# A change to a kernel

A Trainium2 kernel in Tile. Each change is traced through the code before it is run; then its result is given, and at the end why.

## The inputs

From the reference program:

~~~python
D_MODEL = 1024
BATCH = 1
SEQ = 512
DEPTH = 1
D_PLE = 256
HEAD_DIM = 64
ROPE_DIM = HEAD_DIM // 4
ROPE_THETA = 500000.0
N_HEADS_A = 8
N_HEADS_B = 8
WIDTH_A = N_HEADS_A * HEAD_DIM
WIDTH_B = N_HEADS_B * HEAD_DIM
N_IDX_HEADS = 8
IDX_DIM = 64
TOPK_MAX = 256
Q_BLOCK = 128
EPS = 1e-6
NEG = -1e30
SPLITS = (WIDTH_A, HEAD_DIM, HEAD_DIM, WIDTH_A,
          N_IDX_HEADS * IDX_DIM, IDX_DIM, N_IDX_HEADS,
          WIDTH_B, WIDTH_B, WIDTH_B, N_HEADS_B, WIDTH_B)
D_IN = sum(SPLITS)
ROPE_THETA_2 = 10000.0
BLOCK = 128
SWA_HEADS = 8
SWA_KV_HEADS = 2
SWA_GROUP = SWA_HEADS // SWA_KV_HEADS
WINDOW = 128
MLA_HEADS = 8
MLA_NOPE_DIM = 64
MLA_ROPE_DIM = 32
MLA_V_DIM = 64
MLA_QK_DIM = MLA_NOPE_DIM + MLA_ROPE_DIM
Q_LORA_RANK = 384
KV_LORA_RANK = 256
D_FF = -(-8 * D_MODEL // (3 * 256)) * 256
IN_WIDTH = int(sum(IN_SIZES))
IN_OFFSETS = [int(v) for v in np.cumsum(IN_SIZES)[:-1]]
_drawn_inputs = setup_inputs
def setup_inputs(seed=0):
    out = dict(first_inputs(seed))
    for name, value in second_inputs(seed + 1).items():
        if name != "x":
            out[name + "_2"] = value
    return out
def setup_inputs(seed=0):
    import zlib
    import numpy as np
    out = dict(_drawn_inputs(seed))
    spreads = {}
    factors = {'g_post': 4.427,
     'g_ple': 4.707,
     'mix_norm_g_2': 8.0,
     'swa_sinks_2': 182.463,
     'q_norm_g_2': 8.0,
     'kv_norm_g_2': 8.0,
     'ffn_norm_g_2': 5.708,
     'final_norm_g_2': 23.931}
    for name, (base, spread) in spreads.items():
        noise = np.random.default_rng([zlib.crc32(name.encode()), seed]).standard_normal(out[name].shape)
        drawn = base * np.exp(spread * noise) if base else spread * noise
        out[name] = __import__('jax').numpy.asarray(drawn.astype(out[name].dtype))
    for name, factor in factors.items():
        out[name] = (out[name] * factor).astype(out[name].dtype)
    return out
~~~

## The kernel

This version passes the check below. Parts that the changes do not touch are left out, as marked.

~~~python
import itertools
from contextlib import ExitStack, contextmanager
import numpy as np
import concourse.bass as bass
import concourse.tile as tile
from concourse import mybir
from concourse._compat import with_exitstack
from concourse.masks import make_identity
F32 = mybir.dt.float32
FR = mybir.dt.float32r
AF = mybir.ActivationFunctionType
OP = mybir.AluOpType
PSUM = bass.MemoryType.PSUM
S = 512
D = 1024
NB = 4
# ... lines 17 to 22 left out
def two_blocks_kernel(
# ... lines 24 to 27 left out
    w_ukv_2, w_o_swa_2, w_o_mla_2, w_out_2, ffn_norm_g_2, w_gate_2, w_up_2, w_down_2,
    final_norm_g_2, rope_tab, out,
):
    nc = tc.nc
    pool = ctx.enter_context(tc.tile_pool(name="sb", bufs=1))
    psum = ctx.enter_context(tc.tile_pool(name="ps", bufs=1, space=PSUM))
    def unit(name, tag, shape=None, dt=FR):
        return pool.tile(shape or [128, 8, 512], dt, name=name, tag=tag)
    def q4(name, shape=None, dt=F32):
        return pool.tile(shape or [128, 1024], dt, name=name, tag="q4", bufs=2)
    def p2(name, shape=None, dt=F32):
        return pool.tile(shape or [128, 512], dt, name=name, tag="p2", bufs=6)
    def att_tile():
        return pool.tile([128, 512], F32, name="att", tag="att", bufs=1)
    def small(name, n=1, bufs=6):
        return pool.tile([128, n], F32, name=name, tag=f"s{n}_{bufs}", bufs=bufs)
    def mm_bank():
        return psum.tile([128, 512], F32, name="mm", tag="mm", bufs=3)
    def t_bank(name="T"):
        return psum.tile([128, 4, 128], F32, name=name, tag="T", bufs=2)
    def s_bank(name="S"):
        return psum.tile([128, 512], F32, name=name, tag="S", bufs=2)
    def av_bank(name="AV"):
        return psum.tile([128, 512], F32, name=name, tag="AV", bufs=1)
    def blk(i):
        return slice(i * 128, (i + 1) * 128)
# ... lines 54 to 60 left out
    PGO, Q2O = "all", "wait"
    AHEAD = 2
    LATE = {"mla": 3, "pg1": 16, "q2": 8, "o21": 10}
# ... lines 64 to 67 left out
    ident = pool.tile([128, 128], F32, name="ident", tag="ident")
    make_identity(nc, ident)
# ... lines 70 to 75 left out
    ropes = {0: pool.tile([128, NB, 16], F32, name="rope0", tag="rope")}
    xs = unit("xs", "U3", [128, NB, 1024], F32)
    xv = x.rearrange("(b p) d -> p b d", p=128)
    def g_bcast(g, n=1024):
        t = q4("gb")
        nc.sync.dma_start(t[:, :n], bass.AP(tensor=g.tensor, offset=g.offset, ap=[[0, 128], [1, n]]))
        return t
    specs = {
# ... lines 84 to 103 left out
        "e1": ([(w_ple, 512, 512, 0)], 2),
        "pg0": ([(w_ple_gate, 0, 512, 0)], 8),
        "pg1": ([(w_ple_gate, 512, 512, 0)], 8),
        "q2": ([(w_in_2, 0, 512, 0)], 8),
        "kv2": ([(w_in_2, 512, 256, 0)], 8),
        "ql": ([(w_in_2, 768, 384, 0)], 8),
        "kvl": ([(w_in_2, 1152, 288, 0)], 8),
        "ga0": ([(w_in_2, 1440, 512, 0)], 8),
        "ga1": ([(w_in_2, 1952, 512, 0)], 8),
        "gb0": ([(w_in_2, 2464, 512, 0)], 8),
        "gb1": ([(w_in_2, 2976, 512, 0)], 8),
        "uq0": ([(w_uq_2, 0, 192, 0)], 3),
        "ukv0": ([(w_ukv_2, 0, 256, 0)], 2),
        "os0": ([(w_o_swa_2, 0, 256, 0)], 4),
        "uq1": ([(w_uq_2, 192, 192, 0)], 3),
        "ukv1": ([(w_ukv_2, 256, 256, 0)], 2),
        "os1": ([(w_o_swa_2, 256, 256, 0)], 4),
        "uq2": ([(w_uq_2, 384, 192, 0)], 3),
        "ukv2": ([(w_ukv_2, 512, 256, 0)], 2),
        "os2": ([(w_o_swa_2, 512, 256, 0)], 4),
        "uq3": ([(w_uq_2, 576, 192, 0)], 3),
        "ukv3": ([(w_ukv_2, 768, 256, 0)], 2),
        "os3": ([(w_o_swa_2, 768, 256, 0)], 4),
        "om0": ([(w_o_mla_2, 0, 512, 0)], 4),
        "om1": ([(w_o_mla_2, 512, 512, 0)], 4),
# ... lines 129 to 152 stand in the diff
                nc.sync.dma_start(
                    raw[:, :, at:at + n],
                    w[k0 * 128:(k0 + nk) * 128, c0:c0 + n].rearrange("(k p) c -> p k c", p=128))
            raws.append(raw)
    def convert_to(i):
        while len(ws) <= min(i, len(stream) - 1):
            load_to(len(ws))
            pieces, k0, nk, ncols = stream[len(ws)]
            raw = raws[len(ws)]
            hi, lo = [pool.tile([128, 1024], FR, name=t, tag=t, bufs=4)[:, :nk * ncols].rearrange(
                "p (k c) -> p k c", c=ncols) for t in ("wh", "wl")]
            cut = (nk + 1) // 2 if fine[0] else nk
            for js in [slice(j, min(nk, j + cut)) for j in range(0, nk, cut)]:
                nc.scalar.copy(hi[:, js], raw[:, js])
                mark[0] = nc.vector.tensor_sub(lo[:, js], raw[:, js], hi[:, js].bitcast(F32)).ins
            ws.append((hi, lo))
    def used(i):
        spent.add(i)
        while upto[0] in spent:
            upto[0] += 1
        convert_to(upto[0] + 3)
        load_to(upto[0] + 5)
    side = []
    mark = [None]
    def side_task():
        with tc.issue_after(mark[0]):
            side.pop(0)()
    late, done, ordered_ = [], set(), [False]
    def tick(n=1):
        for e in late:
            e[0] -= n
        due = [e for e in late if e[0] <= 0]
        late[:] = [e for e in late if e[0] > 0]
        for e in due:
            e[1]()
    def product(name, act, evac, tok, order="mid", parts=4, ready=None):
        pieces, nkc = specs[name]
        ncols = sum(q[2] for q in pieces)
        f0 = first_of[name]
        step = 1024 // ncols
        ng = -(-nkc // step)
        if order == "mid":
            blocks = [[g] for g in range(ng)]
        elif order == "head":
            blocks = [list(range(min(2, ng)))] + [[g] for g in range(2, ng)]
        elif order == "tail":
            blocks = [[g] for g in range(ng - min(2, ng))] + [list(range(ng - min(2, ng), ng))]
        else:
            blocks = [list(range(ng))]
        seq = []
        for b in blocks:
            kcs = [kc for g in b for kc in range(g * step, min(nkc, g * step + step))]
            seq += [(t, 0, S, kc) for t in range(parts) for kc in kcs]
        if ready:
            seq = [(t, 0, S, kc) for kc in range(nkc) for t in range(parts)]
        if order == "wait":
            cut = min(nkc, 2 * step)
            seq = ([(t, 0, S, kc) for t in range(FIRST) for kc in range(cut)]
                   + [(t, 0, S, kc) for t in range(FIRST) for kc in range(cut, nkc)]
                   + [(t, 0, S, kc) for t in range(FIRST, parts) for kc in range(nkc)])
        if order == "half":
            cut = min(nkc, 2 * step)
            seq = ([(t, 0, S // 2, kc) for t in range(parts) for kc in range(cut)]
                   + [(t, 0, S // 2, kc) for t in range(parts) for kc in range(cut, nkc)]
                   + [(t, S // 2, S // 2, kc) for t in range(parts) for kc in range(nkc)])
        end_of = {kc // step: i for i, (_, _, _, kc) in enumerate(seq)}
        ps = {}
        for i, (t, n0, nn, kc) in enumerate(seq):
            while ready and not ready(kc):
                yield 0
            if t not in ps:
                spare = t == 3 and (ready or order != "all" or ordered_[0] and not fine[0])
                ps[t] = s_bank("mm") if spare else mm_bank()
            g, j = divmod(kc, step)
            convert_to(f0 + g)
            wh, wl = ws[f0 + g]
            ah, al = act(kc)
            if tok:
                o = ps[t][:, :ncols]
                ops = [(ah[:, blk(t)], wh[:, j]), (ah[:, blk(t)], wl[:, j]), (al[:, blk(t)], wh[:, j])]
            else:
                c = slice(t * 128, (t + 1) * 128)
# ... lines 235 to 237 left out
            last = kc == nkc - 1 and n0 + nn == S
            for k, (x_, m) in enumerate(ops):
                nc.tensor.matmul(o, x_, m, start=kc == 0 and k == 0 and n0 == 0, stop=last and k == 2)
            if end_of[g] == i:
                used(f0 + g)
            if last:
                rest = evac(t, ps[t][:, :ncols] if tok else ps[t])
                if rest and ordered_[0]:
                    late.append([LATE[name] if name in LATE else LATE["mla"], rest])
                elif rest:
                    rest()
            yield ncols / 512 if tok else nn / 512
            tick(ncols / 512 if tok else nn / 512)
        late.append([max([e[0] for e in late], default=0), lambda: done.add(name)])
        tick(0)
    def run(gen, every=0):
        for i, _ in enumerate(gen):
            if every and side and i % every == every - 1:
                side_task()
        tick(1e9)
    @contextmanager
    def ordered():
        ordered_[0] = True
        with tc.manual_schedule(engines={mybir.EngineType.PE}):
            yield
            tick(1e9)
        ordered_[0] = False
    def weave(a, b, share=1.0):
        owed, price = {a: 0.0, b: 0.0}, {a: 1.0, b: share}
        while owed:
            for g in sorted(owed, key=owed.get):
# ... lines 269 to 272 left out
                if c:
                    owed[g] += c * price[g]
                    yield c
                    break
            else:
                yield 0
    def taker(*gens):
        g = itertools.chain(*gens)
        owed = [0.0]
        def take(n):
            owed[0] += n
            while owed[0] > 0:
                c = next(g, None)
                if not c:
                    tick(1e9)
# ... lines 288 to 292 left out
    def interleave(steps, take, every=0):
        fine[0] = True
        end = max(t + p[1] + p[2] for t, (_, p) in enumerate(steps))
        with ordered():
            for t in range(end + 1):
                per, _, _, fr = steps[min(t, len(steps) - 1)][1]
# ... lines 299 to 304 left out
                for u, (st, p) in enumerate(steps):
                    if u + p[1] + p[2] == t:
                        st.values()
                for u, (st, p) in enumerate(steps):
# ... lines 309 to 317 left out
    def pair_act(hh, hl):
        return lambda kc: (hh[:, kc, :], hl[:, kc, :])
    def split(hi, lo, src, scale=None):
        if scale is None:
            nc.scalar.copy(hi, src)
            nc.vector.tensor_sub(lo, src, hi.bitcast(F32))
        else:
            nc.scalar.activation(hi, src, AF.Copy, scale=scale)
            nc.vector.scalar_tensor_tensor(lo, src, scale, hi.bitcast(F32), op0=OP.mult, op1=OP.subtract)
    def rstd(ss, n, f=1.0):
        v = small("var")
        nc.gpsimd.tensor_scalar(v, ss, f / n, EPS, op0=OP.mult, op1=OP.add)
        r = small("rstd")
        nc.gpsimd.tensor_tensor(r, v, mhalf, op=OP.pow)
        return r
    def rstd2(ss, n, f=1.0):
        v = small("var")
        nc.gpsimd.tensor_scalar(v, ss[:, 0:1], 1.0 / n, EPS / (f * f), op0=OP.mult, op1=OP.add)
        nc.gpsimd.tensor_scalar(v, ss[:, 1:2], 1.0 / n, v, op0=OP.mult, op1=OP.add)
        r = small("rstd")
        nc.gpsimd.tensor_tensor(r, v, mhalf, op=OP.pow)
        return r
    def sum_sq(src, ss, n=512):
        j = p2("junk")
        nc.scalar.activation(j[:, :n], src, AF.Square, accum_out=ss)
    def to_T(src, n, hh, hl, tb):
        for c in range(0, n, 4):
            m = min(4, n - c)
            T = t_bank()
            for i in range(m):
                nc.tensor.transpose(T[:, i, :], src[:, blk(c + i)], ident)
            split(hh[:, c:c + m, blk(tb)], hl[:, c:c + m, blk(tb)], T[:, :m, :])
    def norm_T(xt, gb, hh, hl, tb):
        xn = q4("xn")
        ss = small("ss")
        nc.scalar.activation(xn, xt, AF.Square, accum_out=ss)
        r = rstd(ss, D)
        nc.vector.scalar_tensor_tensor(xn, xt, r, gb, op0=OP.mult, op1=OP.mult)
        return lambda: to_T(xn, 8, hh, hl, tb)
    def rope_into(dst, src, c0, half, tb, heads, tmp=None):
        rope = ropes[0 if c0 == 0 else 1]
        c = c0 if c0 == 0 else c0 - 16
        cos = rope[:, tb, c:c + half][:, None, :].to_broadcast([128, heads, half])
        sin = rope[:, tb, c + half:c + 2 * half][:, None, :].to_broadcast([128, heads, half])
        n = heads * half
        t = p2("ropet", [128, 512]) if tmp is None else tmp
        a = [t[:, i * n:(i + 1) * n].rearrange("p (h d) -> p h d", d=half) for i in range(2)]
        nc.vector.tensor_mul(a[0], src[:, :, half:2 * half], sin)
        nc.vector.tensor_mul(a[1], src[:, :, 0:half], sin)
        nc.vector.tensor_mul(dst[:, :, 0:half], src[:, :, 0:half], cos)
        nc.vector.tensor_mul(dst[:, :, half:2 * half], src[:, :, half:2 * half], cos)
        nc.vector.tensor_sub(dst[:, :, 0:half], dst[:, :, 0:half], a[0])
        nc.vector.tensor_add(dst[:, :, half:2 * half], dst[:, :, half:2 * half], a[1])
    def q_stack(qs, T, tb, scale=None):
        for o in range(2):
            a, b = (slice(0, 64), slice(64, 128)) if o == 0 else (slice(64, 128), slice(0, 64))
            q_half(qs[a, o::2, blk(tb)], qs[b, o::2, blk(tb)], T[a], scale)
    def q_half(hi, lo, src, scale):
        if scale is None:
            nc.scalar.copy(hi, src)
        else:
            nc.scalar.activation(hi, src, AF.Copy, scale=scale)
        nc.vector.scalar_tensor_tensor(lo, src, 1.0 if scale is None else scale, hi.bitcast(F32),
                                       op0=OP.mult, op1=OP.subtract)
    def softmax_step(Sb, n, mask, sink=None, cq=None):
        P = p2("P")
        nm = small("nm")
        mark[0] = nc.vector.tensor_tensor_reduce(P[:, :n], Sb[:, :n], mask, op0=OP.add, op1=OP.min, scale=1.0,
                                                 scalar=3e38 if sink is None else sink[0], accum_out=nm).ins
        bias = nm
        if cq is not None:
            bias = small("bias")
            nc.gpsimd.tensor_scalar(bias, nm, cq, cq, op0=OP.subtract, op1=OP.add)
        rs = small("rs")
        nc.scalar.activation(P[:, :n], P[:, :n], AF.Exp, bias=bias, scale=-1.0, accum_out=rs)
        if sink is not None:
            es = small("es")
# ... lines 395 to 403 left out
    class Step:
        def __init__(self, scores, turn, values):
            self.scores, self.turn, self.values = scores, turn, values
    class Head:
        def __init__(self, h, qk, v, pair, mask_of, soft, keys, groups, pt_tiles, value_plan, needs=frozenset()):
            self.needs = needs
            self.h, self.qk, self.v, self.pair = h, qk, v, pair
            self.P, self.pt, self.av = {}, {}, None
            self.steps = []
            for qb in range(NB):
                self.steps.append(Step(
                    lambda take, qb=qb: self.do_scores(take, qb, keys(qb), mask_of, soft),
                    lambda qb=qb: self.do_turn(qb, keys(qb), groups, pt_tiles),
                    lambda qb=qb: self.do_values(qb, groups, value_plan)))
# ... lines 418 to 424 left out
        def do_turn(self, qb, keys, groups, pt_tiles):
# ... lines 426 to 428 left out
            ph, pl, place = self.pt[g]
            P = self.P.pop(qb)
            T = t_bank()
# ... lines 432 to 435 left out
        def do_values(self, qb, groups, value_plan):
# ... lines 437 to 441 left out
            ph, pl, _ = self.pt.pop(g)
# ... lines 443 to 450 left out
    class Pair:
        def __init__(self, then):
            self.then, self.att = then, None
# ... lines 454 to 476 left out
    def window_tiles(g):
        ph, pl = q4("ph", [128, 4, 256], FR), q4("pl", [128, 4, 256], FR)
        def place(qb, T):
            k0 = max(0, qb - 1)
            return [(lambda t, kb=kb: t[:, kb, blk(qb - kb)], T[:, kb - k0, :]) for kb in range(k0, qb + 1)]
# ... lines 482 to 489 left out
    def silu_gate(dst, ps):
        th = p2("th")
        nc.scalar.activation(th, ps, AF.Tanh, scale=0.5)
        nc.vector.scalar_tensor_tensor(dst, th, 1.0, ps, op0=OP.add, op1=OP.mult)
    hh, hl = unit("hh", "U0"), unit("hl", "U1")
    ss0 = pool.tile([128, 2], F32, name="ss0", tag="ss0")
    halves = [slice(0, 512), slice(512, 1024)]
    fine[0] = True
    for tb in range(NB):
# ... lines 499 to 507 left out
    for i, c in enumerate(halves):
        xn = p2("xn")
        nc.vector.scalar_tensor_tensor(xn, xs[:, 0, c], r, gb[:, c], op0=OP.mult, op1=OP.mult)
        to_T(xn, 4, hh[:, 4 * i:4 * i + 4], hl[:, 4 * i:4 * i + 4], 0)
    for tb in range(1, NB):
# ... lines 513 to 519 left out
    nc.sync.dma_start(bfb, bass.AP(tensor=b_forget.tensor, offset=b_forget.offset, ap=[[0, 128], [1, 8]]))
    def ev_misc(tb, ps):
# ... lines 522 to 528 left out
        T = t_bank()
# ... lines 530 to 538 left out
    def ev_rope_q(qs, scale):
        def f(tb, ps):
# ... lines 541 to 545 left out
            T = t_bank()
# ... lines 547 to 559 left out
    ft = p2("lf")
# ... lines 561 to 579 left out
    for tb in range(1, NB):
# ... lines 581 to 589 left out
    T = t_bank()
    for tb in range(NB):
# ... lines 592 to 621 left out
    def ev_gate(au):
        def f(c, ps):
            th = p2("th")
# ... lines 625 to 699 left out
    for pi in range(4):
        pair = Pair(lambda att, pi=pi: half_gated(att, aa, pi))
        for h in (2 * pi, 2 * pi + 1):
            steps += causal_head(
                h, lambda Sb, qb, k0, n, h=h: qk_shared(qa, kik[1], h, Sb, qb, k0, n), lambda kb: va[:, kb, :], pair,
# ... lines 705 to 721 left out
    xr = unit("xr", "U5", [128, NB, 1024], F32)
    for tb in range(NB):
        nc.sync.dma_start(xr[:, tb, :], xv[:, tb, :])
    ssq = pool.tile([128, NB, 2], F32, name="ssq", tag="ssq")
    x2h, x2l = unit("x2h", "U0"), unit("x2l", "U1")
    pst = unit("pst", "U4", [128, NB, 256], F32)
    nc.sync.dma_start(pst, p.rearrange("(b p) d -> p b d", p=128))
    pT = [pool.tile([128, 2, 512], FR, name="pT", tag=f"V{i}") for i in range(2)]
    for tb in range(NB):
        to_T(pst[:, tb, :], 2, pT[0], pT[1], tb)
    gb = g_bcast(g_post)
    def ev_out(nh):
        def f(tb, ps):
            nc.vector.tensor_mul(ob[:, tb, 512 * nh:512 * nh + 512], ps, gb[:, 512 * nh:512 * nh + 512])
            sum_sq(ps, ssq[:, tb, nh:nh + 1])
            if nh == 1:
                nc.vector.scalar_tensor_tensor(xr[:, tb, :], ob[:, tb, :], rstd2(ssq[:, tb, :], D), xr[:, tb, :],
                                               op0=OP.mult, op1=OP.add)
                to_T(xr[:, tb, :], 8, x2h, x2l, tb)
        return f
    run(product("out0", pair_act(mh, ml), ev_out(0), True))
    run(product("out1", pair_act(mh, ml), ev_out(1), True, "tail"))
    eb = unit("eb", "U4", [128, NB, 1024], F32)
    def ev_e(nh):
        def f(tb, ps):
            nc.scalar.copy(eb[:, tb, 512 * nh:512 * nh + 512], ps)
        return f
    for nh in range(2):
        run(product(f"e{nh}", lambda kc: (pT[0][:, kc, :], pT[1][:, kc, :]), ev_e(nh), True))
    gs = unit("gs", "U2", [128, 4, 1024], F32)
    for i, g in enumerate((g_ple, mix_norm_g_2)):
        nc.sync.dma_start(gs[:, i, :], bass.AP(tensor=g.tensor, offset=g.offset, ap=[[0, 128], [1, 1024]]))
    gple, gmix = gs[:, 0, :], gs[:, 1, :]
    h2h, h2l = unit("h2h", "U3"), unit("h2l", "U6")
    ssg = pool.tile([128, NB, 2], F32, name="ssg", tag="ssg")
    x3d = tc.dram_tile([S, D], F32, name="x3d")
    x3v = x3d.rearrange("(b p) d -> p b d", p=128)
    def ev_pg(nh):
        def f(tb, ps):
            th = p2("th")
            nc.scalar.activation(th, ps, AF.Tanh, scale=0.5)
            e = eb[:, tb, 512 * nh:512 * nh + 512]
            nc.vector.scalar_tensor_tensor(e, th, 1.0, e, op0=OP.add, op1=OP.mult)
            sum_sq(e, ssg[:, tb, nh:nh + 1])
            eg = [eb[:, tb, 0:512], p2("eg") if nh else eb[:, tb, 0:512]]
            nc.gpsimd.tensor_mul(eg[nh], e, gple[:, 512 * nh:512 * nh + 512])
            if nh == 1:
                r = rstd2(ssg[:, tb, :], D, 0.5)
                for i in range(2):
                    xx = xr[:, tb, 512 * i:512 * i + 512]
                    nc.vector.scalar_tensor_tensor(xx, eg[i], r, xx, op0=OP.mult, op1=OP.add)
                nc.sync.dma_start(x3v[:, tb, :], xr[:, tb, :])
                return norm_T(xr[:, tb, :], gmix, h2h, h2l, tb)
        return f
    X2 = pair_act(x2h, x2l)
    run(product("pg0", X2, ev_pg(0), True, "head"))
    H2 = pair_act(h2h, h2l)
    ropes[1] = pool.tile([128, NB, 96], F32, name="rope1", tag="ct")
# ... lines 780 to 788 left out
    q2 = unit("q2", "U0")
    k2 = [pool.tile([128, 2, 512], FR, name="k2", tag=f"V{i}") for i in range(2)]
    v2 = [pool.tile([128, NB, 2, 64], FR, name="v2", tag=f"V{2 + i}") for i in range(2)]
    sk = pool.tile([128, 2, 8], F32, name="sk", tag="sk")
    nc.sync.dma_start(sk[:, 0, :], bass.AP(tensor=swa_sinks_2.tensor, offset=swa_sinks_2.offset,
                                           ap=[[0, 128], [1, 8]]))
    nc.vector.tensor_scalar(sk[:, 1, :], sk[:, 0, :], -1.0, None, op0=OP.mult)
    def ev_q2(tb, ps):
        st = p2("qst")
        rope_into(st.rearrange("p (h d) -> p h d", d=64), ps.rearrange("p (h d) -> p h d", d=64), 16, 32, tb, 8)
        def f():
            T = t_bank()
            for i in range(4):
                nc.tensor.transpose(T[:, i, :], st[:, blk(i)], ident)
            q_stack(q2, T, tb, -0.125)
        return f
    def ev_kv2(tb, ps):
        st = p2("kst", [128, 2, 2, 64])
        rope_into(st[:, :, 0, :], ps[:, 0:128].rearrange("p (h d) -> p h d", d=64), 16, 32, tb, 2)
        nc.vector.tensor_copy(st[:, :, 1, :], st[:, :, 0, :])
        T = t_bank()
        for i in range(2):
            nc.tensor.transpose(T[:, i, :], st[:, i].rearrange("p a d -> p (a d)"), ident)
        for i in range(2):
            split(k2[i][:, 0, blk(tb)], k2[i][:, 1, blk(tb)], T[:, i, :])
            nc.scalar.copy(v2[i][:, tb, 0, :], ps[:, 128 + 64 * i:192 + 64 * i])
            nc.vector.tensor_sub(v2[i][:, tb, 1, :], ps[:, 128 + 64 * i:192 + 64 * i], v2[i][:, tb, 0, :].bitcast(F32))
    with ordered():
        for _ in itertools.chain(product("pg1", X2, ev_pg(1), True, PGO), product("q2", H2, ev_q2, True, Q2O)):
            pass
    run(product("kv2", H2, ev_kv2, True))
    gq, gkv = p2("gq"), p2("gkv")
    for t, g, n in ((gq, q_norm_g_2, 384), (gkv, kv_norm_g_2, 256)):
        nc.sync.dma_start(t[:, :n], bass.AP(tensor=g.tensor, offset=g.offset, ap=[[0, 128], [1, n]]))
    cq = unit("cq", "U4")
    ckl = pool.tile([128, 2, 512], FR, name="ckl", tag="idx")
    def lat_norm(ps, n, g, hh_, hl_, tb):
        st = p2("lat")
        ss = small("ss")
        nc.scalar.activation(st[:, :n], ps, AF.Square, accum_out=ss)
        r = rstd(ss, n)
        nc.vector.scalar_tensor_tensor(st[:, :n], ps, r, g, op0=OP.mult, op1=OP.mult)
# ... lines 831 to 836 left out
    run(product("ql", H2, ev_ql, True))
    run(product("kvl", H2, ev_kvl, True))
    as_ = unit("as", "U1")
    as_done = []
    ta2, tb2 = unit("ta2", "U2", dt=F32), unit("tb2", "U5", dt=F32)
    def swa_qk(h):
        def f(Sb, qb, k0, n):
            kv = h // 4
            ks = slice(k0, k0 + n)
            nc.tensor.matmul(Sb[:, :n], q2[:, h, blk(qb)], k2[kv][:, 0, ks], start=True, stop=False)
            nc.tensor.matmul(Sb[:, :n], q2[:, h, blk(qb)], k2[kv][:, 1, ks], start=False, stop=True)
        return f
    steps = []
    for pi in range(4):
        pair = Pair(lambda att, pi=pi: (split(as_[:, pi, :], as_[:, 4 + pi, :], att), as_done.append(pi)))
# ... lines 852 to 854 left out
    interleave(paced(steps, SWA), taker(*[product(f"ga{g}", H2, ev_tanh(ta2, g), False, "all") for g in range(2)],
                                        *[product(f"gb{g}", H2, ev_tanh(tb2, g), False, "all") for g in range(2)]))
    SC = -(96.0 ** -0.5)
    am, am_done, qm, km, vm = unit("am", "U0"), set(), [], [], {}
    stages = {}
    def stage(pi):
        if pi == 0:
            return p2("stage", [128, 256])
        tag = "V3" if pi < 3 else "V0"
        if tag not in stages:
            t = pool.tile([128, 4, 256], F32, name="stage", tag=tag)
            stages[tag] = itertools.cycle([t[:, i, :] for i in range(4)])
        return next(stages[tag])
    def heads_T(st, dst, pi, tb, scale):
        def f():
            T = t_bank()
            for i in range(2):
                nc.tensor.transpose(T[:96, i, :], st[:, 96 * i:96 * i + 96], ident)
            d = dst[0][:96, pi % 2]
            split(d[:, 0:2, blk(tb)], d[:, 2:4, blk(tb)], T[:96, :2], scale)
        return f
    def mla_qkv(pi):
        if not qm:
            qm.append(pool.tile([128, 2, 4, 512], FR, name="qm", tag="U3"))
            km.append(pool.tile([128, 2, 4, 512], FR, name="km", tag="U6"))
        vm[pi] = pool.tile([128, NB, 2, 2, 64], FR, name="vm", tag=f"V{(0, 2, 1, 3)[pi]}")
        def ev_uq(tb, ps):
# ... lines 882 to 884 left out
            nc.scalar.copy(s3[:, :, :64], p3[:, :, :64])
            rope_into(s3[:, :, 64:], p3[:, :, 64:], 80, 16, tb, 2, st[:, 192:256])
            return heads_T(st, qm, pi, tb, SC)
        def ev_ukv(tb, ps):
# ... lines 889 to 891 left out
            nc.scalar.copy(s3[:, :, :64], p3[:, :, :64])
# ... lines 893 to 895 left out
        yield from product(f"uq{pi}", lambda kc: (cq[:, kc, :], cq[:, 3 + kc, :]), ev_uq, True, "all")
        yield from product(f"ukv{pi}", lambda kc: (cq[:, 6 + kc, :], ckl[:, kc, :]), ev_ukv, True, "all")
    def am_split(pi):
        return lambda att: (split(am[:, pi, :], am[:, 4 + pi, :], att), am_done.add(pi))
    def mla_qk(pi, i):
        def f(Sb, qb, k0, n):
            q, k, o = qm[0][:96, pi % 2], km[0][:96, pi % 2], Sb[:, :n]
            nc.tensor.matmul(o, q[:, i, blk(qb)], k[:, i, :n], start=True, stop=False)
            nc.tensor.matmul(o, q[:, i, blk(qb)], k[:, 2 + i, :n], start=False, stop=False)
            nc.tensor.matmul(o, q[:, 2 + i, blk(qb)], k[:, i, :n], start=False, stop=True)
        return f
    def ev_ys(g):
        def f(c, ps):
            d = ta2[:, 2 * g + c, :]
            nc.vector.scalar_tensor_tensor(d, d, 1.0, ps, op0=OP.add, op1=OP.mult)
        return f
    def swa_out(g):
        while len(as_done) < 4:
            yield 0
        yield from product(f"os{g}", lambda kc: (as_[:, kc, :], as_[:, 4 + kc, :]), ev_ys(g), False, "all", 2)
    run(weave(mla_qkv(0), swa_out(0)))
    steps = []
    for pi in range(4):
        pair = Pair(am_split(pi))
        for i in range(2):
            steps += paced(causal_head(
                i, mla_qk(pi, i), lambda kb, pi=pi, i=i: vm[pi][:, kb, i].rearrange("p a d -> p (a d)"), pair,
                needs={f"uq{pi}", f"ukv{pi}"}), MLA)
    yh = []
    def ev_ym(g):
        def f(c, ps):
            if not yh:
                yh.extend((unit("yh", "U4"), unit("yl", "U6")))
            i = 4 * g + c
            t = p2("ym")
            nc.vector.scalar_tensor_tensor(t, tb2[:, i, :], 1.0, ps, op0=OP.add, op1=OP.mult)
            nc.vector.tensor_add(t, t, ta2[:, i, :])
            split(yh[0][:, i, :], yh[1][:, i, :], t, 0.5)
        return f
    def mla_out(g, ready=None):
        return product(f"om{g}", lambda kc: (am[:, kc, :], am[:, 4 + kc, :]), ev_ym(g), False, ready=ready)
    interleave(steps, taker(*[weave(mla_qkv(g), swa_out(g), SHARE) for g in range(1, 4)],
# ... lines 938 to 1014 stand in the diff
_INS = ['x', 'p', 'w_in', 'b_forget', 'w_branch_a', 'w_branch_b', 'w_merge', 'w_out', 'g_pre', 'g_post',
        'w_ple', 'w_ple_gate', 'g_ple', 'mix_norm_g_2', 'w_in_2', 'swa_sinks_2', 'q_norm_g_2', 'w_uq_2',
        'kv_norm_g_2', 'w_ukv_2', 'w_o_swa_2', 'w_o_mla_2', 'w_out_2', 'ffn_norm_g_2', 'w_gate_2', 'w_up_2',
        'w_down_2', 'final_norm_g_2']
_SHAPES = {
    'x': (S, D), 'p': (S, 256), 'w_in': (D, 3792), 'b_forget': (8,), 'w_branch_a': (512, D),
    'w_branch_b': (512, D), 'w_merge': (D, 2 * D), 'w_out': (D, D), 'g_pre': (D,), 'g_post': (D,),
    'w_ple': (256, D), 'w_ple_gate': (D, D), 'g_ple': (D,), 'mix_norm_g_2': (D,), 'w_in_2': (D, 3488),
    'swa_sinks_2': (8,), 'q_norm_g_2': (384,), 'w_uq_2': (384, 768), 'kv_norm_g_2': (256,),
    'w_ukv_2': (256, D), 'w_o_swa_2': (512, D), 'w_o_mla_2': (512, D), 'w_out_2': (D, D),
    'ffn_norm_g_2': (D,), 'w_gate_2': (D, DFF), 'w_up_2': (D, DFF), 'w_down_2': (DFF, D),
    'final_norm_g_2': (D,),
}
def _rope_tables():
    pos = np.arange(S, dtype=np.float32)[:, None]
    half = 8
    fa = np.float32(500000.0) ** (-np.arange(half, dtype=np.float32) / np.float32(half))
    f64 = np.float32(10000.0) ** (-np.arange(0, 64, 2, dtype=np.float32) / np.float32(64))
    f32_ = np.float32(10000.0) ** (-np.arange(0, 32, 2, dtype=np.float32) / np.float32(32))
    cols = []
    for fr in (fa, f64, f32_):
        ang = pos * fr[None, :]
        cols += [np.cos(ang), np.sin(ang)]
    return np.ascontiguousarray(np.concatenate(cols, axis=1).astype(np.float32))
def kernel(**inputs):
# ... lines 1040 to 1043 left out
    for name in _INS:
        a = np.ascontiguousarray(np.asarray(inputs[name]).reshape(_SHAPES[name]))
        arrays[f"in_{name}_dram"] = a
        args.append(nc.dram_tensor(f"in_{name}_dram", a.shape, mybir.dt.from_np(a.dtype), kind="ExternalInput").ap())
    tab = _rope_tables()
    arrays["rope_tab_dram"] = tab
    args.append(nc.dram_tensor("rope_tab_dram", tab.shape, F32, kind="ExternalInput").ap())
    args.append(nc.dram_tensor("out_0_dram", (S, D), F32, kind="ExternalOutput").ap())
# ... lines 1052 to 1054 left out
    return np.asarray(r.results[0]["out_0_dram"]).reshape(1, S, D)
~~~

## The check

Each version is built for the chip and then run in the instruction-level simulator with its race detector on. The run must end, and the outputs must be finite and agree with the reference within bounds. A version can fail by a data race, a semaphore race, a deadlock, NaN or inf, wrong values, a read of memory that it has not written, or a refusal by the build. The simulator fills memory that was never written with NaN and refuses most reads of bytes that still belong to an earlier tile. Tile gives a tile its slot at its first write; tiles of one tag take their slots in the order in which the code first writes them, while other ready work may be reordered; a deadlock over slots is found when the kernel is built.

## Change 1, to the kernel above

~~~diff
--- before.py
+++ after.py
@@ -129,24 +129,72 @@
         "o20": ([(w_out_2, 0, 512, 0)], 8),
         "o21": ([(w_out_2, 512, 512, 0)], 8),
     }
+    SEVEN = {"A11": ("B11", 1, True), "S1": ("T1", 3, True), "S2": ("T2", 2, True), "A12": ("B21", 1, False),
+             "S3": ("T3", 2, False), "A22": ("T4", 4, True), "S4": ("B22", 3, False)}
+    ring, sums = {}, []
+    class Quarters:
+        n_loads, n_sums = 0, 0
+        def __init__(self, w, c0, n):
+            self.w, self.c0, self.half, self.parts = w, c0, n // 2, {}
+        def view(self, t):
+            return t[:, :4 * self.half].rearrange("p (k c) -> p k c", c=self.half)
+        def load(self, name):
+            i, Quarters.n_loads = Quarters.n_loads % 6, Quarters.n_loads + 1
+            if i not in ring:
+                if i < 4:
+                    if 0 not in ring:
+                        t = unit("quart", "U3", [128, 4, 1024], F32)
+                        ring.update({j: t[:, j, :] for j in range(4)})
+                else:
+                    ring[i] = pool.tile([128, 1024], F32, name="quart", tag="raw", bufs=2)
+            t = self.parts[name] = self.view(ring[i])
+            c, k = self.c0 + self.half * (name[1] == "2"), 512 * (name[2] == "2")
+            nc.sync.dma_start(t, self.w[k:k + 512, c:c + self.half].rearrange("(k p) c -> p k c", p=128))
+        def add(self, name):
+            if not sums:
+                sums.append(pool.tile([128, 1024], F32, name="qsum", tag="idx"))
+                sums.extend(q4("qsum") for _ in range(2))
+            i, Quarters.n_sums = Quarters.n_sums % 3, Quarters.n_sums + 1
+            t = self.parts[name] = self.view(sums[i])
+            a, op, b = {"S1": ("A21", OP.add, "A22"), "S2": ("S1", OP.subtract, "A11"),
+                        "S3": ("A11", OP.subtract, "A21"), "S4": ("A12", OP.subtract, "S2")}[name]
+            nc.gpsimd.tensor_tensor(t, self.parts[a], self.parts[b], op=op)
+        def part(self, name):
+            for q in {"S1": ("A21", "A22"), "A11": ("A11",), "A12": ("A12",)}.get(name, ()):
+                self.load(q)
+            if name[0] == "S":
+                self.add(name)
+            return self.parts[name]
+    specs_tail = {f"dn{i}": ([(w_down_2, 512 * i, 512, 0)], 22) for i in range(2)}
+    quartered = []
     for i in range(6):
-        n = 512 if i < 5 else 256
-        specs[f"fg{i}"] = ([(w_gate_2, 512 * i, n, 0)], 8)
-        specs[f"fu{i}"] = ([(w_up_2, 512 * i, n, 0)], 8)
-    for i in range(2):
-        specs[f"dn{i}"] = ([(w_down_2, 512 * i, 512, 0)], 22)
+        for w in (w_gate_2, w_up_2):
+            quartered.append(Quarters(w, 512 * i, 512 if i < 5 else 256))
+    early = ("A11", "A12")
+    seven = [(g, name) for g in (0, 1) for name in early]
+    seven += [(g, name) for g in (0, 1) for name in SEVEN if name not in early]
+    seven += [(g, name) for g in range(2, 12) for name in SEVEN]
     stream, first_of = [], {}
-    for name, (pieces, nkc) in specs.items():
-        first_of[name] = len(stream)
-        ncols = sum(q[2] for q in pieces)
-        step = 1024 // ncols
-        stream += [(pieces, k, min(step, nkc - k), ncols) for k in range(0, nkc, step)]
+    def enter(some):
+        for name, (pieces, nkc) in some.items():
+            first_of[name] = len(stream)
+            ncols = sum(q[2] for q in pieces)
+            step = 1024 // ncols
+            stream.extend((pieces, k, min(step, nkc - k), ncols) for k in range(0, nkc, step))
+    enter(specs)
+    first_of["seven"] = len(stream)
+    stream += [(quartered[g], name, 4, quartered[g].half) for g, name in seven]
+    enter(specs_tail)
+    specs.update(specs_tail)
     raws, ws = [], []
     fine = [False]
     spent, upto = set(), [0]
     def load_to(i):
         while len(raws) <= min(i, len(stream) - 1):
             pieces, k0, nk, ncols = stream[len(raws)]
+            if isinstance(pieces, Quarters):
+                raws.append(pieces.part(k0))
+                continue
             raw = pool.tile([128, 1024], F32, name="raw", tag="raw", bufs=2)
             raw = raw[:, :nk * ncols].rearrange("p (k c) -> p k c", c=ncols)
             for w, c0, n, at in pieces:
@@ -938,77 +986,177 @@
                             mla_out(0, lambda kc: left[0] <= AHEAD and kc in am_done)))
     run(mla_out(1))
     yh, yl = yh
-    x4 = unit("x4", "U3", [128, NB, 1024], F32)
+    x4 = unit("x4", "U5", [128, NB, 1024], F32)
+    x4d = tc.dram_tile([S, D], F32, name="x4d")
+    x4v = x4d.rearrange("(b p) d -> p b d", p=128)
     for tb in range(NB):
         nc.sync.dma_start(x4[:, tb, :], x3v[:, tb, :])
-    h3h, h3l = unit("h3h", "U0"), unit("h3l", "U1")
     gffn = g_bcast(ffn_norm_g_2)
+    h3f = unit("h3f", "U2", dt=F32)
+    acts = {}
+    def act_pair(name):
+        if name not in acts:
+            if name == "T4":
+                acts[name] = [pool.tile([128, 4, 256], FR, name="t4", tag=f"V{i}") for i in range(2)]
+            else:
+                names, tag = {"B11": (("B11", "B21"), "U0"), "B21": (("B11", "B21"), "U0"),
+                              "T3": (("T3", "B22"), "U1"), "B22": (("T3", "B22"), "U1"),
+                              "T1": (("T1", "T2"), "U6"), "T2": (("T1", "T2"), "U6")}[name]
+                t = unit("acts", tag, [128, 4, 4, 256])
+                for i, n in enumerate(names):
+                    acts[n] = [t[:, 2 * i], t[:, 2 * i + 1]]
+        return acts[name]
+    def act_split(name, tb, src):
+        hi, lo = act_pair(name)
+        split(hi[:, :, blk(tb % 2)], lo[:, :, blk(tb % 2)], src)
+    def quarters_T(xn, tb):
+        for c in range(0, 8, 4):
+            T = t_bank()
+            for i in range(4):
+                nc.tensor.transpose(T[:, i, :], xn[:, blk(c + i)], ident)
+            nc.scalar.copy(h3f[:, c:c + 4, blk(tb)], T)
+            if tb < 2:
+                act_split(("B11", "B21")[c // 4], tb, h3f[:, c:c + 4, blk(tb)])
+        if tb < 2:
+            return
+        b11, b21 = [h3f[:, c:c + 4, blk(tb - 2)] for c in (0, 4)]
+        b12, b22 = [h3f[:, c:c + 4, blk(tb)] for c in (0, 4)]
+        t1, t2, t3, t4 = [p2("tsum", [128, 4, 128]) for _ in range(4)]
+        nc.gpsimd.tensor_sub(t1, b12, b11)
+        act_split("T1", tb, t1)
+        nc.gpsimd.tensor_sub(t2, b22, t1)
+        act_split("T2", tb, t2)
+        nc.gpsimd.tensor_sub(t3, b22, b12)
+        act_split("T3", tb, t3)
+        nc.gpsimd.tensor_sub(t4, t2, b21)
+        act_split("T4", tb, t4)
+        act_split("B22", tb, b22)
     def ev_o2(nh):
         def f(tb, ps):
             xx = x4[:, tb, 512 * nh:512 * nh + 512]
             nc.vector.tensor_add(xx, xx, ps)
             if nh == 1:
-                return norm_T(x4[:, tb, :], gffn, h3h, h3l, tb)
+                nc.sync.dma_start(x4v[:, tb, :], x4[:, tb, :])
+                xn = q4("xn")
+                ss = small("ss")
+                nc.scalar.activation(xn, x4[:, tb, :], AF.Square, accum_out=ss)
+                r = rstd(ss, D)
+                nc.vector.scalar_tensor_tensor(xn, x4[:, tb, :], r, gffn, op0=OP.mult, op1=OP.mult)
+                return lambda: quarters_T(xn, tb)
         return f
     run(product("o20", pair_act(yh, yl), ev_o2(0), True))
-    H3 = pair_act(h3h, h3l)
-    fa = {}
-    def chunk(i):
-        return fa[i // 4][:, i % 4, :], fa[i // 4][:, 4 + i % 4, :]
-    places = ["U5", "U2", "U4", "U6"]
-    groups = [(0, 4), (4, 4), (8, 4), (12, 4), (16, 4), (20, 2)]
-    for gi, (c0, n) in enumerate(groups):
-        if gi == 5:
-            f5 = [pool.tile([128, 2, 512], FR, name="fa5", tag=f"V{i}") for i in range(2)]
-        ag = [pool.tile([128, 2, 512], F32, name="ag", tag=f"V{2 + i}") for i in range(2)]
-        def ev_g(c, ps, ag=ag):
-            silu_gate(ag[c // 2][:, c % 2, :], ps)
-        if gi < 4:
-            fa[gi] = unit(f"fa{gi}", places[gi])
-        elif gi == 4:
-            f4 = [q4("fa4", [128, 2, 512], FR) for _ in range(2)]
-            f4.append(pool.tile([128, 2, 512], FR, name="fa4", tag="idx"))
-            f4 = [(t[:, 0, :], t[:, 1, :]) for t in f4] + [(p2("fa4", dt=FR), p2("fa4", dt=FR))]
-        def place(i):
-            if i < 16:
-                return chunk(i)
-            if i < 20:
-                return f4[i - 16]
-            return f5[0][:, i - 20, :], f5[1][:, i - 20, :]
-        def ev_u(c, ps, ag=ag, c0=c0):
-            t = ag[c // 2][:, c % 2, :]
-            nc.vector.scalar_tensor_tensor(t, ps, 0.5, t, op0=OP.mult, op1=OP.mult)
-            hi, lo = place(c0 + c)
-            split(hi, lo, t)
-        if gi == 0:
-            with ordered():
-                for _ in itertools.chain(product("o21", pair_act(yh, yl), ev_o2(1), True, "all"),
-                                         product("fg0", H3, ev_g, False, "half", n)):
-                    pass
-        else:
-            run(product(f"fg{gi}", H3, ev_g, False, "mid", n))
-        run(product(f"fu{gi}", H3, ev_u, False, "mid", n))
+    fa_tiles, gates = {}, {}
+    def fa_at(c):
+        i = c // 8
+        if i not in fa_tiles:
+            fa_tiles[i] = unit("fa", ("U5", "U2", "U4")[i], dt=F32)
+        return fa_tiles[i], c % 8
+    class Sevenfold:
+        def __init__(self, g):
+            self.g, self.n, self.R, self.s = g, quartered[g].half // 128, {}, {}
+        def bank(self, i):
+            if i not in self.R:
+                b = s_bank("R") if i == 1 else mm_bank()
+                self.R[i] = b[:, :256 * self.n].rearrange("p (c t) -> p c t", c=self.n)
+            return self.R[i]
+        def sb(self, name):
+            return p2(name)[:, :256 * self.n].rearrange("p (c t) -> p c t", c=self.n)
+        def out(self, half, t, v):
+            c, n = half * self.n, self.n
+            tok = slice(256 * t, 256 * t + 256)
+            if self.g % 2 == 0:
+                if half not in gates:
+                    gates[half] = pool.tile([128, 2, 512], F32, name="ag", tag=f"V{2 + half}")
+                d = gates[half][:, :n, tok]
+                th = self.sb("th")
+                nc.scalar.activation(th, v, AF.Tanh, scale=0.5)
+                nc.vector.scalar_tensor_tensor(d, th, 1.0, v, op0=OP.add, op1=OP.mult)
+            else:
+                ft, at = fa_at(4 * (self.g // 2) + c)
+                nc.vector.tensor_mul(ft[:, at:at + n, tok], v, gates[half][:, :n, tok])
+        def plus(self, name, a, b, op=OP.add):
+            t = self.sb(name)
+            nc.vector.tensor_tensor(t, a, b, op=op)
+            return t
+        def run(self, name, hi, lo):
+            b, i, first = SEVEN[name]
+            bh, bl = act_pair(b)
+            R = self.bank(i)
+            for c in range(self.n):
+                cs = slice(128 * c, 128 * c + 128)
+                for kc in range(4):
+                    for k, (w, m) in enumerate(((hi, bh), (hi, bl), (lo, bh))):
+                        nc.tensor.matmul(R[:, c, :], w[:, kc, cs], m[:, kc, :], start=first and c + kc + k == 0,
+                                         stop=kc == 3 and k == 2, skip_group_check=True)
+                    yield 0.5
+            s, R = self.s, self.R
+            if name == "A11":
+                s["p1"] = self.sb("p1")
+                nc.scalar.copy(s["p1"], R[1])
+            elif name == "S2":
+                s["u2"] = self.plus("u2", s["p1"], R[2])
+            elif name == "A12":
+                self.out(0, 0, R[1])
+            elif name == "S3":
+                s["u3"] = self.plus("u3", s["p1"], R[2])
+                self.out(1, 1, self.plus("c22", s["u3"], R[3]))
+            elif name == "A22":
+                self.out(1, 0, self.plus("c21", s["u3"], R[4], OP.subtract))
+            elif name == "S4":
+                self.out(0, 1, self.plus("c12", s["u2"], R[3]))
+    def sevenfold():
+        groups = {}
+        for i, (g, name) in enumerate(seven, first_of["seven"]):
+            if g not in groups:
+                groups[g] = Sevenfold(g)
+            if name == "S1" and g % 2 == 0:
+                gates.clear() if g else None
+            convert_to(i)
+            for c in groups[g].run(name, *ws[i]):
+                yield c
+                tick(c)
+            used(i)
+    with ordered():
+        for _ in itertools.chain(product("o21", pair_act(yh, yl), ev_o2(1), True, "all"), sevenfold()):
+            pass
     ssf = pool.tile([128, NB, 2], F32, name="ssf", tag="ssf")
     ov = out.rearrange("(b p) d -> p b d", p=128)
-    gfin = unit("gfin", "U0", [128, 4, 1024], F32)[:, 0, :]
-    nc.sync.dma_start(gfin, bass.AP(tensor=final_norm_g_2.tensor, offset=final_norm_g_2.offset,
-                                    ap=[[0, 128], [1, 1024]]))
-    fin = unit("fin", "U1", [128, NB, 1024], F32)
+    gfin = g_bcast(final_norm_g_2)
+    x5 = unit("x5", "U3", [128, NB, 1024], F32)
+    for tb in range(NB):
+        nc.sync.dma_start(x5[:, tb, :], x4v[:, tb, :])
+    fparts = []
+    def place(i):
+        while len(fparts) <= min(21, i + 3):
+            j = len(fparts)
+            if j < 20:
+                if j % 4 == 0:
+                    t = unit("fs", ("U0", "U6", "U1", "U5", "U2")[j // 4])
+                    fparts_at[0] = t
+                hi, lo = fparts_at[0][:, j % 4, :], fparts_at[0][:, 4 + j % 4, :]
+            else:
+                t = pool.tile([128, 2, 512], FR, name="fs", tag=f"V{j - 20}")
+                hi, lo = t[:, 0, :], t[:, 1, :]
+            ft, at = fa_at(j)
+            split(hi, lo, ft[:, at, :], 0.5)
+            fparts.append((hi, lo))
+        return fparts[i]
+    fparts_at = [None]
     def ev_dn(nh):
         def f(tb, ps):
             c = halves[nh]
-            xx, o = x4[:, tb, c], fin[:, tb, c]
+            xx = x5[:, tb, c]
             nc.vector.tensor_add(xx, xx, ps)
             sum_sq(xx, ssf[:, tb, nh:nh + 1])
             if nh == 0:
-                nc.gpsimd.tensor_mul(o, xx, gfin[:, c])
+                nc.gpsimd.tensor_mul(xx, xx, gfin[:, c])
                 return
             r = rstd2(ssf[:, tb, :], D)
-            oa = fin[:, tb, halves[0]]
-            nc.scalar.activation(oa, oa, AF.Copy, scale=r)
-            nc.vector.scalar_tensor_tensor(o, xx, r, gfin[:, c], op0=OP.mult, op1=OP.mult)
+            xa = x5[:, tb, halves[0]]
+            nc.scalar.activation(xa, xa, AF.Copy, scale=r)
+            nc.vector.scalar_tensor_tensor(xx, xx, r, gfin[:, c], op0=OP.mult, op1=OP.mult)
             for q in halves if tb == NB - 1 else [slice(0, 1024)]:
-                nc.sync.dma_start(ov[:, tb, q], fin[:, tb, q])
+                nc.sync.dma_start(ov[:, tb, q], x5[:, tb, q])
         return f
     for nh in range(2):
         run(product(f"dn{nh}", place, ev_dn(nh), True, "mid" if nh == 0 else "tail"))
~~~

### Trace

1. The diff, hunk by hunk.
 - Hunk 1 removes the `fg`/`fu` specs and adds `SEVEN` and `Quarters`. `Quarters` has a ring of six quarter buffers (four in a U3 tile, two of tag `raw`) and three sum buffers (one of tag `idx`, two of tag `q4`). The weight stream becomes specs, then `seven`, then `dn0`/`dn1`. `load_to` branches on `Quarters`.
 - Hunk 2 moves `x4` from U3 to U5 and adds the DRAM tile `x4d`. It adds `h3f` (U2) and the activation pairs on U0, U1, U6, V0 and V1.
 - `ev_o2` now stores x4, normalises into a `q4` tile and returns `quarters_T`.
 - `Sevenfold` uses one S bank plus `mm` banks, `p2` temporaries, gates on V2/V3 and fp32 `fa` tiles on U5, U2, U4.
 - The down product reloads `x5` (U3), takes `gfin` from `q4`, and splits `fa` late into U0, U6, U1, U5, U2, V0, V1.

2. Is the algebra right? `name[1]` selects the output half and `name[2]` the contraction half. S1=A21+A22, S2=S1-A11, S3=A11-A21, S4=A12-S2; T1=B12-B11, T2=B22-T1, T3=B22-B12, T4=T2-B21. Bank 1 holds A11·B11, copied to `p1`, then A12·B21 is added, giving C11. Bank 2 holds S2·T2, so `u2`=p1+R2; then S3·T3 is added, so `u3`=p1+R2 over both. Bank 3 holds S1·T1, so c22=u3+R3; after S4·B22, c12=u2+R3. c21=u3-A22·T4. This is the Winograd form, with each read placed before the next accumulation changes its bank.

3. Do the PSUM flags serve two column groups in one bank? `start=first and c + kc + k == 0` fires once. The Trainium skill's PSUM page says that a first matmul clears the bits of the whole bank in the written quadrants. Group c=1 then finds its bits clear and overwrites. Its width is 2*256=512 fp32, one bank. The later product has first=False and adds. The flags hold.

4. Can a ring slot be overwritten before its readers are emitted? `used(i)` gives conversions through i+4 and loads through i+6. The first loads go to slots 0..3 (A11, A12 of g=0, then of g=1), then A21 and A22 of g=0 to 4 and 5. Entry s9, (1,S1), overwrites slots 0 and 1; the last add that needs (0,A12) is S4 at s8. Middle groups: the A22 load of the next group, at e8, overwrites A11, whose last add is S3 at e4. The A11 load two groups on, at e14, overwrites A22, converted at e5 (conversions are through e12). At the end, dn's first `raw` tile comes at e7 with conversions through e5, so every read of ring slots 4 and 5 is already emitted. The ring is sound.

5. Are the sum contents safe? `n_sums % 3` makes S4 overwrite S1, with conversions through e4 and S1 at e1. The next S1 overwrites S2 after S4 has used it. Contents are fine; their slots are a separate question.

6. Which `q4` tiles are live when the sums get slots? `q4` has bufs=2. `gffn = g_bcast(...)` takes one slot before o20. It is read by `scalar_tensor_tensor(xn, x4[:, tb, :], r, gffn, ...)` for tb=0..3, so it stays until tb=3. The `xn` tiles share the one remaining slot in turn. The sums keep theirs through the adds of g=11, since `sums` is filled once and reused.

7. When is the first `q4` sum written? o21 has 8 chunks of 512 columns, step 2, hence four entries f0..f0+3. With order "all", `seq` is t-major, so `end_of[g]` for g=0..3 all fall within t=3:
 - kc=5: `used(f0+2)`, upto=f0+3, `load_to(f0+8)` reaches s4=(0,S1). It writes `sums[0]`, tag `idx`.
 - kc=7: `used(f0+3)`, upto=f0+4=s0, `load_to(s0+5)` reaches s5. The order is s0..s3 early, s4 S1, s5 S2, so `part("S2")` calls `add`, i=1, and `nc.gpsimd.tensor_tensor(t, ...)` writes `sums[1]`, a `q4` tile.

8. Is xn for tb=3 written before or after that? In `product`, `if end_of[g] == i: used(f0 + g)` stands above `if last: rest = evac(...)`. The same iteration (t=3, kc=7) satisfies both. So the code writes `sums[1]` first, and `xn` of tb=3 only afterwards, in `nc.scalar.activation(xn, x4[:, tb, :], AF.Square, ...)`. First writes in tag `q4` run: gffn, xn0, xn1, xn2, sums[1], xn3 (after o20, only nh=1 makes xn).

9. Follow the slots. xn2's reads are its transposes, delayed by LATE 10, so they are issued after the remaining o21 work and about two units into `sevenfold`. They need nothing from xn3, so xn2 releases and `sums[1]` takes that slot. Now the two slots are gffn and sums[1]. xn3 needs one of them. gffn is released only after the tb=3 multiply, which writes into xn3. sums[1] is released only after its last use, adds and conversions of later groups. Those conversions need `wh`/`wl` buffers (bufs=4) freed by seven's matmuls, which need T1 and the rest from `quarters_T` of tb=3, which reads xn3. Both releases depend on xn3, and xn3 waits for either: a cycle.

10. Could reordering escape it? Tiles of one tag get first writes in code order, so xn3 cannot overtake sums[1]. `sums[2]`, first written at `used(s0)`, comes later still and changes nothing. The tag has no third slot.

11. Remaining places. `fa` tile 0 on U5 follows the x4 reads and the store; tile 1 on U2 begins at chunk 8, after the h3f reads; tile 2 on U4 follows yh. Gates are cleared at S1 for even g before A12 creates new ones. GpSimd operands of the T sums are SBUF only (`h3f`, `p2`), as the skill's PSUM rule demands. The scaling by 0.5 sits in `split(..., 0.5)` and is applied once. None of these meets a fault before the cycle.

12. Weighing: the algebra, flags and ring contents hold. The `q4` tag fails: the look-ahead in `used` claims its last free slot with a long-lived sum just before the tb=3 norm needs it, while gffn holds the other. This is independent of timing and should be found as a slot deadlock when the kernel is built.

Verdict before the run: it deadlocks (chance of passing: 4 in 100).

### Result

The version deadlocked.

~~~text
DeadlockException: Deadlock detected!
Tile raw_11826 (needed by I-11827, InstDMACopy from kernel.py::201) is waiting for a slot of tag 'raw' (without tag= or offset=, a tile's tag is its name) of pool 'sb' (bufs=2); all of that tag's slots are held by quart_9254, quart_9256.
Tile x5_11938 (needed by I-11939, InstDMACopy from kernel.py::1127) is waiting for a slot of tag 'U3' of pool 'sb' (bufs=1); all of that tag's slots are held by quart_9046.
Tile xn_9275 (needed by I-9277, InstActivation from kernel.py::1042) is waiting for a slot of tag 'q4' of pool 'sb' (bufs=2); all of that tag's slots are held by gb_8951, qsum_9259.
If the tiles on a line above must be live at the same time, raise bufs= for their tag or give some of them another tag.
  line 1200, in kernel: with tile.TileContext(nc, schedule_with_timeline_sim=True) as tc:
~~~

## Trying a fix

Steps 6 to 9 found this: the message's q4 line shows `xn_9275` waiting while `gb_8951` is `gffn` and `qsum_9259` is `sums[1]`. The raw and U3 lines follow from it. The norm weights must leave q4; V2 is idle until the gates.

~~~diff
--- before.py
+++ after.py
@@ -992,5 +992,7 @@
     for tb in range(NB):
         nc.sync.dma_start(x4[:, tb, :], x3v[:, tb, :])
-    gffn = g_bcast(ffn_norm_g_2)
+    gffn = pool.tile([128, 1024], F32, name="gffn", tag="V2")
+    nc.sync.dma_start(gffn, bass.AP(tensor=ffn_norm_g_2.tensor, offset=ffn_norm_g_2.offset,
+                                    ap=[[0, 128], [1, 1024]]))
     h3f = unit("h3f", "U2", dt=F32)
     acts = {}
~~~

With `gffn` in V2, `sums[1]` holds one q4 slot, and the other passes from xn2 to xn3 and then to `sums[2]`; the transposes of xn2 and xn3 need neither sum. The first gate in V2 comes after the last read of `gffn`. The tile has V2's 4 KiB, so space should not grow. A later slot fault or the accuracy of the sevenfold product remains the risk, the smaller weight. Chance of passing: 80 in 100.

The patched version passed the check.

The run confirms the cure: the build orders every instruction, and the outputs agree with the reference in the simulator; the patched version was not run on a chip. The norm weights did not have to be the tile that left q4: the message offers a higher `bufs=` for the tag, or another tag for some of its tiles. `xn3` now gets a q4 slot beside `sums[1]`. The change stays whole and no space is added. What is given up is slot freedom in V2: the first write of `gates[0]` has to wait for the last read of `gffn`.

## Why change 1 failed

The rule is Tile's slot order: a tile gets its slot at its first write, in code order within its tag, and keeps it until its last use. The check states the first two parts, and the message bears out the last: `gb_8951` and `qsum_9259` still hold both q4 slots. Before the change, look-ahead loads wrote only `raw` tiles, and q4 was not taken for `fa4` until group 4, so `gffn` and the `xn` tiles shared the tag alone.

On a chip. The build stops while the instructions are being ordered, so no program exists and nothing reaches a chip.

The trace in hindsight. The forecast was right, and steps 7 to 9 decided it.

Step 9 is false in "about two units into `sevenfold`": of 10, one tick follows its own iteration and 8 follow t=3, which leaves one unit, two ticks of 0.5. Step 11 is false in "Gates are cleared at S1 for even g before A12 creates new ones" for g=0: `gates.clear() if g else None` skips it, and A12 stands at s1, before S1 at s4. Neither touches the cycle.

The patched version's result supports the algebra and flags in simulation, and no second fault showed.

To carry over. When a change adds a tile to a shared tag, list that tag's first writes in code order, and for each tile the last use that frees its slot. A look-ahead call can place a first write before an evacuation in the same iteration. A tile that waits for a slot deadlocks when every holder's last use depends on that tile.
